# A change to a kernel

A Trainium2 kernel in raw Bass. Each change is traced through the code before it is run; then its result is given, and at the end why.

## The inputs

From the reference program:

~~~python
D_MODEL = 1024
BATCH = 1
SEQ = 512
DEPTH = 2
DEC_BATCH = 8
DEC_SEQ = 8
PAST_LEN = 4096
PAGE_SIZE = 128
D_MIX = D_MODEL
D_CONV = D_MIX // 4
CONV_WIDTH = 31
N_GDN_HEADS = 4
GDN_HEAD_DIM = D_MIX // (2 * N_GDN_HEADS)
D_GDN = N_GDN_HEADS * GDN_HEAD_DIM
GDN_CONV = 4
GDN_CHUNK = 64
D_LRU = D_MIX - D_CONV - D_GDN
N_LRU_BLOCKS = 4
LRU_BLOCK = D_LRU // N_LRU_BLOCKS
LRU_CONV = 4
LRU_C = 8.0
D_FF = 2816
N_EXPERTS = 8
TOP_K = 2
D_FF_EXPERT = 1408
MOE_BLOCK = 128
N_DENSE_LAYERS = (DEPTH + 1) // 2
N_MOE_LAYERS = DEPTH // 2
EPS = 1e-6
IN_SIZES = (D_CONV, D_CONV, 3 * D_GDN, D_GDN, N_GDN_HEADS, N_GDN_HEADS, D_LRU, D_LRU)
D_IN = sum(IN_SIZES)
kernel_name = 'hybrid_conv_gdn_rglru_adaln_step'
~~~

## The kernel

This version passes the check below. Parts that the changes do not touch are left out, as marked.

~~~python
from contextlib import ExitStack
import concourse.bass as bass
from concourse import mybir
F32 = mybir.dt.float32
U32 = mybir.dt.uint32
F32R = mybir.dt.float32r
ALU = mybir.AluOpType
ACT = mybir.ActivationFunctionType
AX_X = mybir.AxisListType.X
P = 128
L = 2
TP = 512
NB = 8
NS = 8
TS = NB * NS
T = TP + TS
HN = T // 2
HP = TP - HN
G9 = NB + 1
D = 1024
KD = D // P
M_ADA = 6 * KD
M_IN = 24
FF = 22
NE = 8
FE = 11
H = 4
WA = 31
WQ = 4
EPS = 1e-6
RING = 4
SLOT = FE * P
WK = KD * P
# ... lines 34 to 42 left out
ROUNDS = max(-(-min(T, 2 * T // (r + 1)) // CAPS[r]) for r in range(NE))
# ... lines 44 to 50 left out
CW = WQ - 1 + TP + NB * (WQ - 1 + NS)
# ... lines 52 to 57 left out
NCH = 5
C_ID, C_TRI, C_BTRI, C_BONE, C_BM, C_IOTA, C_LVL = 0, 128, 256, 320, 384, 392, 400
# ... lines 60 to 68 left out
    _n += _w
# ... lines 70 to 86 stand in the diff
        _f += _nf
        _t += _nt
LOG1P = [1.0 / (2 * i + 1) for i in range(9, 0, -1)]
def build(nc, io):
    ctx = ExitStack()
    with ctx:
        sb = lambda name, shape, dt=F32: ctx.enter_context(nc.sbuf_tensor(name, shape, dt))
# ... lines 94 to 96 left out
        ring_f = sb("ring", [P, RING3 * SLOT])
        RS = sb("RS", [P, T])
        EPSC = sb("EPSC", [P, 2])
        SQ = sb("SQ", [P, 2, T])
        CO = sb("CO", [P, C_END])
# ... lines 102 to 107 stand in the diff
        WAB = sb("WAB", [P, L, KD, 2 * H])
# ... lines 109 to 113 left out
        ABt = sb("ABt", [P, NCH, 2 * H])
        SM = sb("SM", [P, 16, NCH * H])
        LM = sb("LM", [P, L, 8, 2])
# ... lines 117 to 134 left out
        with ExitStack() as mixers:
            mixer_sb = lambda name, shape: mixers.enter_context(nc.sbuf_tensor(name, shape, F32))
            PJ = mixer_sb("PJ", [P, M_IN * CW])
            UA = mixer_sb("UA", [P, 2, CA])
            QC = mixer_sb("QC", [P, 12, T])
            XA = mixer_sb("XA", [P, 2, T])
            XL = mixer_sb("XL", [P, 2, T])
            SPR = mixer_sb("SPR", [P, H, P])
            SS = mixer_sb("SS", [P, NB, H, P])
            SC = mixer_sb("SC", [P, 2, NB, WA - 1])
# ... lines 145 to 151 stand in the diff
            HH, HL = split_sb("HH", [P, KD, T]), split_sb("HL", [P, KD, T])
# ... lines 153 to 160 left out
        RX = sb("RX", [P, RAW - RING, WK])
        UH, UL = sb("UH", [P, HIGHS, WK], F32R), sb("UL", [P, HIGHS, WK], F32R)
# ... lines 163 to 172 stand in the diff
        AF = hf[:, 0:2 * T].rearrange("p (b t) -> p b t", b=2)
# ... lines 174 to 189 left out
        ident, tri = CO[:, C_ID:C_ID + P], CO[:, C_TRI:C_TRI + P]
        btri, bone = CO[0:TS, C_BTRI:C_BTRI + TS], CO[0:TS, C_BONE:C_BONE + TS]
        bm, iota = CO[0:TS, C_BM:C_BM + NB], CO[:, C_IOTA:C_IOTA + NE]
# ... lines 193 to 208 stand in the diff
        S = {n: sem(n) for n in names}
# ... lines 210 to 215 stand in the diff
        L8 = [16 * len(range(s, F_ALL, RING)) for s in range(RING)] + [16 * len(range(s, B_FFN, RING3)) for s in range(RING3)] + [0]
        def wait_landed8(eng, rd, q):
            eng.wait_ge(landed8[q % RAW], rd * (16 * NE * NT // RAW) + (L8[q % RAW] + 16 * (q // RAW + 1)))
        free_m, free_s = [S["free_m0"], S["free_m1"]], [S["free_s0"], S["free_s1"]]
        block = ctx.enter_context(nc.Block())
        def slot_of(f0, s):
# ... lines 222 to 251 stand in the diff
                        sp.dma_start(pads, CO[:, 0:D].unsqueeze(1).broadcast_to([P, ROUNDS * TOT // P, D])).then_inc(S["xs_filled"], 16)
                stream(lambda j, s: io["w_out"][l, j * 4 + s], FILL["out", l], KD, 4)
# ... lines 254 to 258 left out
                if l % 2 == 0:
                    for hv in range(2):
                        for i in range(G3):
                            g = hv * G3 + i
                            src, w = (io["ffn_gu"][hv * 2 * FE + i], WK) if i < 2 * FE else (io["ffn_dn"][hv, i - 2 * FE], SLOT)
# ... lines 264 to 267 left out
                else:
# ... lines 269 to 272 left out
                    with sp.Fori(0, rounds) as rd:
                        for q in range(NE * NT):
# ... lines 275 to 282 left out
                            src = io["moe_gu"][expert[p], t] if t < 2 * FE else io["moe_dn"][expert[p], t - 2 * FE]
# ... lines 284 to 291 left out
        tg = lambda g: pair(wk(9 + g))
# ... lines 293 to 307 stand in the diff
                for a in range(2):
                    if 2 * c + a > 0:
                        pe.wait_ge(S["lru_t"], 4 * l + 2 * c + a)
                    mm(PB[5][:, 0:HN], WL[:, a, c, :], XL[:, c, 0:HN], start=True, stop=True)
# ... lines 312 to 317 stand in the diff
                    if r == 0:
                        pe.wait_ge(S["conv_a"], 2 * l + c + 1)
                        src = XA[:, c, :]
                    else:
                        pe.wait_ge(S["ln_sub"], 2 * (l + 1))
                        pe.wait_ge(S["ln_sq"], 2 * l + c + 1)
                        src = SQ[:, c, :]
                    mm(PB[5][:, 0:HN], ONES[:], src[:, 0:HN], start=(c == 0), stop=(c == 1))
                    end = mm(PB[6][:, 0:HN], ONES[:], src[:, HN:T], start=(c == 0), stop=(c == 1))
# ... lines 327 to 332 stand in the diff
            mm(PB[7][0:TS, 80:84], btri, g[0:TS, 16:20], start=True, stop=True)
            mm(PB[7][:, 84:100], ONES[:], g[:, 0:16], start=True, stop=True)
# ... lines 335 to 347 stand in the diff
            for hh in range(H):
                pe.wait_ge(S["l2_sq"], H * l + hh + 1)
                for n in range(NCH):
# ... lines 351 to 366 stand in the diff
# ... lines 367 to 395 left out
            for n in range(NCH):
# ... lines 397 to 424 left out
                z1 = sum(chunk(i)[2] for i in range(n + 1)) + len(LVL_ALL) * l
                pe.wait_ge(S["t_done"], 2 * z1)
# ... lines 427 to 438 stand in the diff
# ... lines 439 to 573 left out
        def moe_pe(pe, l):
# ... lines 575 to 577 left out
            pe.sem_inc(S["mw_used"], 1)
# ... lines 579 to 628 left out
            for n in range(NCH):
# ... lines 630 to 637 left out
                end.then_inc(S["cmb_pe"], 1)
        @block.tensor
        def _(pe):
# ... lines 641 to 647 stand in the diff
                    mm(PB[6][:, 0:HN], ONES[:], SQ[:, k % 2, HN:T], start=(k == 0), stop=(k == KD - 1)).then_inc(S["sq_used"], 1)
            def tile_mms(slot, b):
                for k in range(KD):
                    w = ring[:, slot, k * P:(k + 1) * P]
                    mm(PM[b][:, 0:HN], w, hT[:, k, 0:HN], start=(k == 0), stop=(k == KD - 1))
                    end = mm(PS[b][:, 0:HN], w, hT[:, k, HN:T], start=(k == 0), stop=(k == KD - 1))
                end.then_inc(S["w_used"], 1)
            def wait_free(b, count):
                pe.wait_ge(free_m[b], count)
                pe.wait_ge(free_s[b], count)
# ... lines 658 to 676 stand in the diff
                    rnd(j, False)
            for l in range(L):
                norm_sums(2 * l)
# ... lines 680 to 691 stand in the diff
# ... lines 692 to 696 left out
                end.then_inc(S["ab_pe"], 1)
                def z_tile(i):
                    wait_landed(pe, FILL["z", l], i, 0)
                    wait_free(i % 2, (TILE["z", l] + i) // 2)
                    tile_mms(slot_of(FILL["z", l], i), i % 2)
                mixer_pe(pe, l, z_tile)
                pe.wait_ge(S["ya_ready"], 2 * (l + 1))
# ... lines 704 to 709 left out
                else:
# ... lines 711 to 717 stand in the diff
            for i in range(12):
                act.wait_ge(S["conv_q"], 12 * l + i + 1)
# ... lines 720 to 728 stand in the diff
                    bias = LM[:, l, 6 + a, c:c + 1]
                    fn(lw(a)[:, c, 0:HN], PB[5][:, 0:HN], ACT.Tanh, scale=0.5, bias=bias)
                    fn(lw(a)[:, c, HN:T], PB[6][:, 0:HN], ACT.Tanh, scale=0.5, bias=bias).then_inc(S["lru_t"], 1)
# ... lines 732 to 753 left out
# ... lines 754 to 774 stand in the diff
            for fr in free_m + free_s:
                act.wait_ge(fr, (TILE["z", l] + M_Z) // 2)
            fn(pj[:, ZT:ZT + H, SO - TP:CW], pj[:, ZT:ZT + H, SO - TP:CW], ACT.Silu).then_inc(S["silu_z"], 1)
# ... lines 778 to 803 left out
            def norm_root(u):
# ... lines 805 to 808 left out
# ... lines 809 to 815 stand in the diff
            exp_pairs(0)
            for n in range(NCH):
# ... lines 818 to 845 left out
                fn(hT[:, 2:2 + H, tok], b4(3, P, m), ACT.Copy).then_inc(S["o_copied"], 1)
                if n < 4:
                    act.wait_ge(S["st_pe"], 4 * l + n + 1)
# ... lines 849 to 855 stand in the diff
                act.wait_ge(S["w3_used"], last_use)
            act.activation(high, raw, ACT.Copy).then_inc(S["wh_ready"], 1)
# ... lines 858 to 992 left out
        def _(act):
            fn = act.activation
            def squares(q):
# ... lines 996 to 1002 stand in the diff
                    if KD * q + k >= 2:
                        act.wait_ge(S["sq_used"], KD * q + k - 1)
                    fn(SQ[:, k % 2, :], xT[:, k, :], ACT.Square).then_inc(S["sq_ready"], 1)
            def root(q):
# ... lines 1007 to 1015 stand in the diff
                smp = row[:, SO:CW].rearrange("p (b c) -> p b c", c=WQ - 1 + NS)[:, :, WQ - 1:]
                fn(smp, pv_s(PS[b][:, HP:HN]), ACT.Copy).then_inc(free_s[b], 1)
            def modulate(q):
                l, w = q // 2, q % 2
                act.wait_ge(S["mod_done"], MOD_BATCH[q])
                for k in range(KD):
# ... lines 1022 to 1061 stand in the diff
                if l % 2 == 0:
# ... lines 1063 to 1067 left out
        def mixer_dve(dve, l, then, log1p_steps, modulation):
            t0 = TILE["in", l]
            for c in range(2):
                dve.wait_ge(free_s[c], t0 // 2 + 2)
                sv = lambda ap: ap.rearrange("p (b c) -> p b c", c=WQ - 1 + NS)[:, :, WQ - 1:]
                dve.scalar_tensor_tensor(UA[:, c, WA - 1:AO], pj[:, A_GATE + c, WQ - 1:SO], 1.0, pj[:, A_VAL + c, WQ - 1:SO], ALU.add, ALU.mult).then_inc(S["glu_ready"], 1)
# ... lines 1074 to 1080 stand in the diff
                    smp = src[:, so:].rearrange("p (b c) -> p b c", c=step)[:, :, k:k + NS]
# ... lines 1082 to 1115 left out
            b3 = lambda ap: ap.unsqueeze(1).broadcast_to([P, NCH, H])
# ... lines 1117 to 1124 stand in the diff
            dve.tensor_scalar(sm(2), sm(11), 0.5, 0.5, ALU.mult, ALU.add).then_inc(S["small_ready"], 1)
# ... lines 1126 to 1130 left out
                dve.scalar_tensor_tensor(XA[:, c, HN:T], PB[6][:, 0:HN], -1.0 / 256, XA[:, c, HN:T], ALU.mult, ALU.add).then_inc(S["ln_sub"], 1)
# ... lines 1132 to 1139 left out
            then(dve.tensor_tensor(sq, sq, ti, ALU.mult))
# ... lines 1141 to 1147 stand in the diff
            for c in range(2):
# ... lines 1149 to 1164 left out
            dve.sem_inc(S["ln_used"], 1)
# ... lines 1166 to 1171 left out
            dve.tensor_tensor(sm(7), sm(5), sm(4), ALU.subtract).then_inc(S["small_ready"], 1)
            dve.wait_ge(S["lru_scan"], 2 * (l + 1))
            dve.wait_ge(S["yc_sqrt"], 2 * (l + 1))
            then(dve.reciprocal(RS[:], RS[:]))
# ... lines 1176 to 1191 stand in the diff
            def decay_pairs(n):
# ... lines 1193 to 1229 left out
            for n in range(NCH):
                tok, m, levels = chunk(n)
                q = NCH * l + n
                col = lambda i, hh, rows=m: SM[0:rows, i, n * H + hh:n * H + hh + 1]
# ... lines 1234 to 1283 left out
                        dve.tensor_scalar(w4(7 + b % 2)[0:TS], w4(0)[0:TS], bm[:, b:b + 1], None, ALU.mult).then_inc(S["sm_mask"], 1)
# ... lines 1285 to 1290 left out
                dve.scalar_tensor_tensor(SS[:, b, hh, :], SS[:, b, hh, :], ELS[:, b, hh:hh + 1], b4(6 + b % 2)[:, hh, :], ALU.mult, ALU.add).then_inc(S["sm_upd"], 1)
# ... lines 1292 to 1299 left out
                dve.tensor_tensor(AL[:, pair, :], AF[:, pair % 2, :], f32(AH[:, pair, :]), ALU.subtract).then_inc(S["al_ready"], 1)
# ... lines 1301 to 1317 left out
                        dve.sem_inc(S["af_ready"], 1)
# ... lines 1319 to 1327 left out
                        dve.tensor_tensor(xm[:, TP:T], xm[:, TP:T], tmp, ALU.add).then_inc(S["x_ready"], 2)
        def moe_dve(dve, l, then):
# ... lines 1330 to 1342 left out
            dve.tensor_copy(ORD[:], EX[0:1, 6, :]).then_inc(S["nr_ready"], 1)
# ... lines 1344 to 1350 left out
            dve.scalar_tensor_tensor(NR[:], OV[0:1, 0:1], 1.0, OV[0:1, 1:2], ALU.add, ALU.add).then_inc(S["nr_ready"], 1)
# ... lines 1352 to 1367 left out
            dve.tensor_copy(ROWU[:], ROWF[:]).then_inc(S["nr_ready"], 1)
            rounds = dve.value_load(NR[0:1, 0:1], min_val=1, max_val=ROUNDS)
            dve.sem_inc(S["mw_low"], 1)
# ... lines 1371 to 1375 left out
                dve.tensor_tensor(UL[:, s, :], raw8(i % RAW), f32(UH[:, s, :]), ALU.subtract).then_inc(S["mw_low"], 1)
# ... lines 1377 to 1430 left out
            for n in range(NCH):
# ... lines 1432 to 1434 left out
# ... lines 1435 to 1441 stand in the diff
# ... lines 1442 to 1466 left out
            dve.tensor_tensor(G12[:, 0, :], MX[:, :, 1], MX[:, :, 0], ALU.subtract).then_inc(S["lam_abs"], 1)
# ... lines 1468 to 1479 left out
        def _(dve):
# ... lines 1481 to 1495 left out
# ... lines 1496 to 1505 stand in the diff
# ... lines 1506 to 1508 left out
                dve.sem_inc(S["mod_done"], 1)
# ... lines 1510 to 1526 left out
            def residual_at(l, b, m, g0):
# ... lines 1528 to 1532 left out
# ... lines 1533 to 1538 stand in the diff
            then(dve.memset(EPSC[:, 1:2], EPS * EPS * P))
# ... lines 1540 to 1546 left out
            dve.scalar_tensor_tensor(LM[:, :, 0, :], lam, -1.0, lam, ALU.mult, ALU.min).then_inc(S["lam_abs"], 1)
# ... lines 1548 to 1554 left out
            for l in range(L):
                norm_apply(2 * l)
                mixer_dve(dve, l, then, log1p_steps, modulation)
                f0 = FILL["out", l]
# ... lines 1559 to 1565 left out
                        dve.tensor_tensor(xm[:, TP:T], xm[:, TP:T], tmp, ALU.add).then_inc(S["x_ready"], 2)
# ... lines 1567 to 1574 left out
        def _(pool):
# ... lines 1576 to 1580 left out
            for l in range(L):
                if l > 0:
                    pool.wait_ge(S["out_states"], 16 * 7 * l)
# ... lines 1584 to 1597 stand in the diff
# ... lines 1598 to 1602 left out
                pool.sem_inc(S["pads_ready"], 1)
# ... lines 1604 to 1608 left out
                for i in range(14):
                    m = LRU_X + i if i < 2 else QKV + i - 2
                    pool.wait_ge(free_m[m % 2], (TILE["in", l] + m) // 2 + 1)
# ... lines 1612 to 1621 stand in the diff
                    rows = lambda ap: ap[0:m, :].unsqueeze(1).broadcast_to([m, H, m])
                    if n > 0:
# ... lines 1624 to 1630 stand in the diff
# ... lines 1631 to 1684 left out
    w_in = a["w_in"]
# ... lines 1686 to 1707 left out
        "w_ada": _tiles(np, a["w_ada"]).reshape(L * M_ADA, P, KD * P), "w_in": _tiles(np, w24).reshape(L, M_IN, P, KD * P),
# ... lines 1709 to 1718 left out
_OUT = {"y": (P, KD, T), "n_a": (L, P, 2, NB, WA - 1), "n_ap": (L, P, 2, WA - 1), "n_q": (L, P, 14, G9, WQ - 1),
        "n_l": (L, P, 2 * G9), "n_dp": (L, P, H, P), "n_d": (L, P, NB, H, P)}
def kernel(**inputs):
# ... lines 1722 to 1726 left out
    io = {k: nc.dram_tensor("in_" + k, v.shape, F32, kind="ExternalInput").ap() for k, v in arrays.items()}
    io.update({k: nc.dram_tensor("out_" + k, s, F32, kind="ExternalOutput").ap() for k, s in _OUT.items()})
# ... lines 1729 to 1741 left out
~~~

## The check

Each version is built for the chip and then run in the instruction-level simulator with its race detector on. The run must end, and the outputs must be finite and agree with the reference within bounds. A version can fail by a data race, a semaphore race, a deadlock, NaN or inf, wrong values, a read of memory that it has not written, or a refusal by the build. The simulator fills memory that was never written with NaN and refuses most reads of bytes that still belong to an earlier tile. The race detector takes semaphore waits and drains, with what follows from them, as order. Queue order serves between TensorE's matmuls and transposes, except in the row-tile case below; on another engine it does not order a compute instruction's write after an earlier compute instruction's read, whatever the distance. It also counts as data races, when nothing orders them, two engines on one PSUM bank and 32-partition quadrant, reads included; two matmuls from different row tiles of one tiling mode into one bank and quadrant; and two Pool instructions in which different Q7 cores both read or both write the same 16 partitions, the cores being counted from each operand's start partition. A wait on an engine's compute instruction covers its earlier compute instructions. Most reads of SBUF or PSUM bytes last written under another tensor's name are refused, padding included.

## Change 1, to the kernel above

~~~diff
--- before.py
+++ after.py
@@ -70,17 +70,19 @@
 PCOLS = _n
 M_Z = H
 M_CONV = M_IN - M_Z
-ADA_WITH, ADA_MID = (2, 1), (KD * 2, 0)
-ADA_FIRST = L * M_ADA - sum(ADA_WITH) * M_CONV - sum(ADA_MID)
-ADA_BATCH = (0, ADA_FIRST, ADA_FIRST + ADA_WITH[0] * M_CONV, L * M_ADA - ADA_WITH[1] * M_CONV, L * M_ADA)
+AG = 4
+ADA_WITH, ADA_MID = (2, 1), (5, 0)
+IN_ROUNDS = M_CONV // 4
+ADA_FIRST = L * M_ADA // AG - sum(ADA_WITH) * IN_ROUNDS - sum(ADA_MID)
+ADA_BATCH = (0, ADA_FIRST, ADA_FIRST + ADA_WITH[0] * IN_ROUNDS, L * M_ADA // AG - ADA_WITH[1] * IN_ROUNDS, L * M_ADA // AG)
 ADA0 = (ADA_BATCH[1], ADA_BATCH[3])
 IN_BATCH = (1, 3)
+ADA_AFTER = ((0, 2), (1,))
 MOD_BATCH = {0: 1, 1: 2, 2: 3, 3: 4}
 FILL, TILE = {}, {}
 _f = _t = 0
 for _l in range(L):
-    _stages = [("ada", ADA_FIRST, 0)] if _l == 0 else []
-    _stages += [("in", (1 + ADA_WITH[_l]) * M_CONV, M_CONV), ("z", M_Z, M_Z), ("mid", ADA_MID[_l], 0), ("out", KD, KD)]
+    _stages = [("in", M_CONV, M_CONV), ("z", M_Z, M_Z), ("out", KD, KD)]
     _stages += [("ffn", 0, 2 * G3)] if _l % 2 == 0 else []
     for _s, _nf, _nt in _stages:
         FILL[_s, _l], TILE[_s, _l] = _f, _t
@@ -102,6 +104,7 @@
         ONES = sb("ONES", [P, P])
         PA = sb("PA", [P, L, PCOLS])
         CT = sb("CT", [P, KD, G9])
+        CQ = sb("CQ", [P, KD, P // AG])
         MOD = sb("MOD", [P, L, M_ADA, G9])
         AM = sb("AM", [P, 2 * L, KD, G9])
         TMP = sb("TMP", [P, 2, TS])
@@ -145,7 +148,7 @@
             SCQ = mixer_sb("SCQ", [P, 14, NB, WQ - 1])
             NA = mixer_sb("NA", [P, 2, NB, WA - 1])
             NQ = mixer_sb("NQ", [P, 14, G9, WQ - 1])
-            MROW = mixer_sb("MROW", [G9, 2, P])
+            MROW = mixer_sb("MROW", [P, 2, P])
             WL = mixer_sb("WL", [P, 2, 2, P])
         with ExitStack() as dense:
             split_sb = lambda name, shape: dense.enter_context(nc.sbuf_tensor(name, shape, F32R))
@@ -163,10 +166,11 @@
         xs_d = nc.dram_tensor("moe_in", (ROUNDS * TOT, D), F32, kind="Internal").ap()
         ys_d = nc.dram_tensor("moe_out", (ROUNDS * TOT, D), F32, kind="Internal").ap()
         PB = [ctx.enter_context(nc.psum_tensor(f"PB{i}", [P, 512], F32)) for i in range(8)]
-        ROW = [PB[7 - b][0:G9, 0:P] for b in range(2)]
-        MID_ROW = [PB[2 * b][0:G9, 0:P] for b in range(2)]
+        ROW = [PB[7][:, (2 + b) * P:(3 + b) * P] for b in range(2)]
         PM, PS = [PB[0], PB[2]], [PB[1], PB[3]]
         pj = PJ[:, :].rearrange("p (m c) -> p m c", c=CW)
+        ada_buf = [SS[:].rearrange("p b h c -> p (b h c)").rearrange("p (s c) -> p s c", s=AG),
+                   QC[:].rearrange("p i t -> p (i t)")[:, 0:AG * WK].rearrange("p (s c) -> p s c", s=AG)]
         ring = ring_f[:, 0:RING * WK].rearrange("p (s c) -> p s c", s=RING)
         raw3 = lambda s, w: ring_f[:, s * SLOT:s * SLOT + w]
         hf = hT[:].rearrange("p k t -> p (k t)")
@@ -193,16 +197,16 @@
         lvl = lambda v, n: CO[0:n, C_LVL + v * P:C_LVL + v * P + n]
         par = lambda name, l, i=0, w=1: PA[:, l, PC[name][0] + i:PC[name][0] + i + w]
         pv_s = lambda ap: ap.rearrange("p (b s) -> p b s", s=NS)
-        names = """ab_gates ab_pe af_ready ah_ready al_ready bc_pe c_act cmb_pe cmb_ready cnt_pe
+        names = """ada_used ada_in0 ada_in1 ss_in ab_gates ab_pe af_ready ah_ready al_ready bc_pe c_act cmb_pe cmb_ready cnt_pe
             consts conv_a conv_l conv_q dd_exp dd_min dd_ready diag_ready dve_own eg_ready f_ready fg_ready free_m0 free_m1
             free_s0 free_s1 gc_pe gelu_ready glu_ready h_main h_mul h_small
             hh_ready hl_ready ht_pe htk_ready in_small kq_pe ks_copied ks_pe ks_tr kt_pe l2_pe l2_sq
-            l2_sqrt lam_abs lg_copied lg_pe lg_rows ln_done ln_mean ln_sq ln_sub ln_sum ln_used lru_g_pe
+            lam_abs lg_copied lg_pe lg_rows ln_done ln_mean ln_sq ln_sub ln_sum ln_used lru_g_pe
             lru_new lru_scan lru_sqrt lru_t lru_tz mat_pe ma_high ma_low ma_ready me_second me_silu me_sum me_up
-            mk_ready mod_done mod_pe moe_done mw_high mw_low mw_used new_states nr_ready
+            mk_ready mod_done mod_pe mw_high mw_low mw_used nr_ready
             o_copied o_pe on_pe on_scaled on_sq on_sqrt ones_ready out_done out_states p_copied p_pe pads_ready
             pool_own q_silu qg_ready r_ready rk_ready row_out rs_sqrt silu_z
-            sm_mask sm_pe sm_upd small_exp small_exp2 small_ready small_tanh sp_exp sp_zero sq_ready sq_used
+            sm_mask sm_pe sm_upd small_exp small_exp2 small_ready sp_exp sq_ready sq_used
             st_done st_pe states_in t_done t_pe tr_evac um_ready vn_copied vn_pe vt_pe w3_used
             w_used wh_ready wl_ready x_ready xg_high xg_in xg_pe xg_ready xs_in xs_filled y_ready ya_ready yb_ready yc_pe yc_ready yc_sq yc_sqrt
             ye_ready ye_stored""".split()
@@ -210,6 +214,7 @@
         landed = [sem(f"landed{i}") for i in range(RING)]
         landed3 = [sem(f"landed3_{i}") for i in range(RING3)]
         fb = [sem(f"bank_free{i}") for i in range(4)]
+        ada_in = [S["ada_in0"], S["ada_in1"]]
         landed8 = landed + landed3 + [sem("landed8_7")]
         back = [sem(f"back{n}") for n in range(NCH)]
         F_ALL = FILL["out", L - 1] + KD
@@ -222,30 +227,51 @@
             return (f0 + s) % RING
         def wait_landed(eng, f0, s, j):
             eng.wait_ge(landed[(f0 + s) % RING], (j + ((f0 + s) // RING + 1)) * 16)
+        X_DONE = {1: 2 * KD, 2: 6 * KD, 3: 8 * KD}
+        def wait_ada(eng, g, j, step):
+            if isinstance(j, int) and g < ADA_FIRST:
+                eng.wait_ge(ada_in[g % 2], 16 * AG * (g // 2 + 1))
+            else:
+                eng.wait_ge(ada_in[0], j * (16 * AG * step) + 16 * AG * (g + 1 - ADA_FIRST // 2))
         @block.sync
         def _(sp):
             first = (("consts", CO), ("params", PA), ("cT", CT), ("x", xT), ("wab", WAB), ("fnorm", FN), ("rw", RW), ("rb", RB))
             for name, dst in first:
                 sp.dma_start(dst[:], io[name]).then_inc(S["consts"], 16)
-            def stream(src, f0, nf, rnd, guard=True):
+            def w_load(src, f0, s, used):
+                if used is not None:
+                    sp.wait_ge(S["w_used"], used)
+                sp.dma_start(ring[:, slot_of(f0, s), :], src).then_inc(landed[slot_of(f0, s)], 16)
+            def stream(src, f0, nf, rnd):
                 with sp.Fori(0, nf // rnd) as j:
                     for s in range(rnd):
-                        if guard:
-                            sp.wait_ge(S["w_used"], j * rnd + (f0 + s - RING + 1))
-                        sp.dma_start(ring[:, slot_of(f0, s), :], src(j, s)).then_inc(landed[slot_of(f0, s)], 16)
+                        w_load(src(j, s), f0, s, j * rnd + (f0 + s - RING + 1))
+            def ada_load(tile0, buf, used):
+                if used is not None:
+                    sp.wait_ge(S["ada_used"], used)
+                for i in range(AG):
+                    sp.dma_start(ada_buf[buf][:, i, :], io["w_ada"][tile0 + i]).then_inc(ada_in[buf], 16)
             for l in range(L):
+                f0 = FILL["in", l]
                 if l == 0:
-                    stream(lambda j, s: io["w_ada"][s], 0, RING, RING, guard=False)
-                    stream(lambda j, s: io["w_ada"][j * RING + (RING + s)], RING, ADA_FIRST - RING, RING)
-                na = ADA_WITH[l]
-                def source(j, s):
-                    if s % (na + 1) == na:
-                        return io["w_in"][l, j * 4 + s // (na + 1)]
-                    return io["w_ada"][j * (4 * na) + (ADA0[l] + s // (na + 1) * na + s % (na + 1))]
-                stream(source, FILL["in", l], (na + 1) * M_CONV, 4 * (na + 1))
-                stream(lambda j, s: io["w_in"][l, M_CONV + s], FILL["z", l], M_Z, M_Z)
-                if ADA_MID[l]:
-                    stream(lambda j, s: io["w_ada"][j * 4 + (ADA_BATCH[2] + s)], FILL["mid", l], ADA_MID[l], 4)
+                    for g in range(ADA_FIRST):
+                        ada_load(g * AG, g % 2, g - 1 if g > 1 else None)
+                        if g % 2 == 1:
+                            for i in (g - 1, g):
+                                w_load(io["w_in"][0, i], 0, i, None)
+                else:
+                    for i in range(RING):
+                        w_load(io["w_in"][l, i], f0, i, f0 + i - RING + 1)
+                    sp.wait_ge(S["x_ready"], X_DONE[2 * l])
+                    sp.wait_ge(S["out_states"], 16 * 7 * l)
+                with sp.Fori(0, IN_ROUNDS) as j:
+                    for s in range(4):
+                        if s in ADA_AFTER[l]:
+                            i = ADA_AFTER[l].index(s)
+                            ada_load(j * (AG * ADA_WITH[l]) + AG * (ADA0[l] + i), 0, j * ADA_WITH[l] + (ADA0[l] + i))
+                        w_load(io["w_in"][l, j * 4 + (RING + s)], f0, RING + s, j * 4 + (f0 + s + 1))
+                for i in range(ADA_MID[l]):
+                    ada_load(AG * (ADA_BATCH[2] + i), 0, ADA_BATCH[2] + i)
                 if l == 0:
                     for dram in (xs_d, ys_d):
                         pads = dram.rearrange("(a p) d -> p a d", p=P)
@@ -293,15 +319,31 @@
         inv_t = lambda hh: tg(hh // 2)[:, 0, hh % 2, :]
         inv_tt = lambda hh: tg(hh // 2)[:, 1, hh % 2, :]
         LVL_ALL = [(n, v) for n in range(NCH) for v in range(chunk(n)[2])]
-        def ada_mms(pe, slot, b, row=None):
+        quads = ident.rearrange("p (q c) -> p q c", q=AG)[:, :, 0:G9]
+        def ada_mms(pe, buf, b):
             for k in range(KD):
-                end = pe.matmul((row or ROW)[b], CT[:, k, :], ring[:, slot, k * P:(k + 1) * P], start=(k == 0), stop=(k == KD - 1))
-            end.then_inc(S["w_used"], 1)
+                for i in range(AG):
+                    rows = slice(i * P // AG, (i + 1) * P // AG)
+                    end = pe.matmul(ROW[b][rows, :], CQ[:, k, :], ada_buf[buf][:, i, k * P:(k + 1) * P], start=(k == 0), stop=(k == KD - 1),
+                                    skip_group_check=True, tile_position=(0, i * P // AG))
+            end.then_inc(S["ada_used"], 1)
         def ada_turn(pe, b, done, col):
             pe.wait_ge(S["row_out"], done)
-            pe.matmul(PB[4][:, col], MROW[:, b, :], ident[0:G9, 0:G9], start=True, stop=True).then_inc(S["mod_pe"], 1)
+            pe.matmul(PB[4][:, col].rearrange("p (q c) -> p q c", q=AG), MROW[:, b, :], quads, start=True, stop=True).then_inc(S["mod_pe"], 1)
         def mixer_pe(pe, l, z_tile):
             mm = pe.matmul
+            def mid_turn(i):
+                if 0 <= i < ADA_MID[l]:
+                    g = ADA_BATCH[2] + i
+                    ada_turn(pe, g % 2, g + 1, slice(i * AG * G9, (i + 1) * AG * G9))
+            def mid(i):
+                mid_turn(i - 1)
+                if i < ADA_MID[l]:
+                    g = ADA_BATCH[2] + i
+                    if i == 0:
+                        pe.wait_ge(S["mod_done"], IN_BATCH[l] + 1)
+                    wait_ada(pe, g, 0, 0)
+                    ada_mms(pe, 0, g % 2)
             pe.wait_ge(S["conv_l"], 2 * (l + 1))
             pe.wait_ge(S["in_small"], 16 * 8 * (l + 1))
             for c in range(2):
@@ -312,6 +354,7 @@
                     mm(PB[6][:, 0:HN], WL[:, a, c, :], XL[:, c, HN:T], start=True, stop=True).then_inc(S["lru_g_pe"], 1)
                 if c == 0:
                     z_tile(0)
+                    mid(0)
             pe.wait_ge(S["lru_t"], 4 * (l + 1))
             for r in range(2):
                 for c in range(2):
@@ -327,6 +370,7 @@
                 end.then_inc(S["ln_sum"], 1)
                 if r == 0:
                     z_tile(1)
+                    mid(1)
             pe.wait_ge(S["small_ready"], 4 * l + 2)
             g = SM[:, 3, :]
             mm(PB[7][:, 64:80], tri, g[:, 0:16], start=True, stop=True)
@@ -335,13 +379,16 @@
             mm(PB[7][0:TS, 100:104], bone, g[0:TS, 16:20], start=True, stop=True)
             mm(PB[7][:, 104:136], ONES[0:TS, :], GSEL[:].rearrange("p b h -> p (b h)"), start=True, stop=True).then_inc(S["gc_pe"], 1)
             z_tile(2)
+            mid(2)
             z_tile(3)
+            mid(3)
             pe.wait_ge(S["ln_mean"], 2 * (l + 1))
             for c in range(2):
                 pe.wait_ge(S["yc_sq"], 2 * l + c + 1)
                 mm(PB[5][:, 0:HN], ONES[:], SQ[:, c, 0:HN], start=(c == 0), stop=(c == 1))
                 end = mm(PB[6][:, 0:HN], ONES[:], SQ[:, c, HN:T], start=(c == 0), stop=(c == 1))
             end.then_inc(S["yc_pe"], 1)
+            mid(4)
             for b in range(2):
                 pe.wait_ge(free_m[b], (TILE["z", l] + M_Z) // 2)
                 pe.wait_ge(free_s[b], (TILE["z", l] + M_Z) // 2)
@@ -351,16 +398,8 @@
                     tok, m, _ = chunk(n)
                     end = mm(PB[1][0:m, n * H + hh:n * H + hh + 1], SQ[:, hh % 2, tok], ONES[:, 0:1], start=True, stop=True)
                 end.then_inc(S["l2_pe"], 1)
-            for i in range(ADA_MID[l]):
-                if i == 0:
-                    pe.wait_ge(S["mod_done"], IN_BATCH[l] + 1)
-                wait_landed(pe, FILL["mid", l], i, 0)
-                ada_mms(pe, slot_of(FILL["mid", l], i), i % 2, MID_ROW)
-                if i > 0:
-                    ada_turn(pe, (i - 1) % 2, ADA_BATCH[2] + i, slice((i - 1) * G9, i * G9))
-                if i == ADA_MID[l] - 1:
-                    ada_turn(pe, i % 2, ADA_BATCH[2] + i + 1, slice(i * G9, (i + 1) * G9))
-            pe.wait_ge(S["l2_sqrt"], 2 * (l + 1))
+            mid_turn(ADA_MID[l] - 1)
+            pe.wait_ge(S["small_exp2"], 6 * l + 2)
             pe.wait_ge(S["yc_sqrt"], 2 * (l + 1))
             pe.wait_ge(S["q_silu"], 12 * (l + 1))
             b4 = lambda i, rows=P, w=P: PB[i][0:rows, 0:H * w].rearrange("p (h c) -> p h c", h=H)
@@ -427,12 +466,12 @@
                 pe.wait_ge(S["dd_ready"], q + 1)
                 if n < 4:
                     if n == 0:
-                        pe.wait_ge(S["sp_zero"], l + 1)
+                        pe.wait_ge(S["rk_ready"], 2 * (l + 1))
                     for hh in range(H):
                         end = mm(b4(1, m)[:, hh, :], kT(hh), SPR[:, hh, :], start=True, stop=True)
                     end.then_inc(S["ks_pe"], 1)
                 else:
-                    pe.wait_ge(S["states_in"], 16 * 5 * (l + 1))
+                    pe.wait_ge(S["ss_in"], 32 * (l + 1))
                     for hh in range(H):
                         if hh == 2:
                             norm_sum(0)
@@ -641,7 +680,7 @@
             mm = pe.matmul
             def norm_sums(q):
                 if q == 0:
-                    pe.wait_ge(S["ones_ready"], 2)
+                    pe.wait_ge(S["ones_ready"], 3)
                 for k in range(KD):
                     pe.wait_ge(S["sq_ready"], KD * q + k + 1)
                     mm(PB[5][:, 0:HN], ONES[:], SQ[:, k % 2, 0:HN], start=(k == 0), stop=(k == KD - 1))
@@ -658,19 +697,20 @@
             def gemm(l, stage, nt):
                 f0, t0 = FILL[stage, l], TILE[stage, l]
                 na = ADA_WITH[l] if stage == "in" else 0
-                per = 1 + na
+                after = ADA_AFTER[l] if stage == "in" else ()
                 def rnd(j, peeled):
                     for s in range(4):
-                        for i in range(na):
-                            wait_landed(pe, f0, per * s + i, j * per)
-                            ada_mms(pe, slot_of(f0, per * s + i), (na * s + i) % 2)
-                        wait_landed(pe, f0, per * s + na, j * per)
+                        wait_landed(pe, f0, s, j)
                         if not (peeled and t0 + s < 2):
                             wait_free(s % 2, j * 2 + (t0 + s) // 2)
-                        tile_mms(slot_of(f0, per * s + na), s % 2)
-                        for i in range(na):
-                            n = na * s + i
-                            ada_turn(pe, n % 2, j * (4 * na) + (ADA0[l] + n + 1), bass.ds(j * (4 * na * G9) + n * G9, G9))
+                        tile_mms(slot_of(f0, s), s % 2)
+                        if s in after:
+                            i = after.index(s)
+                            wait_ada(pe, ADA0[l] + i, j, na)
+                            ada_mms(pe, 0, (s // 2) % 2)
+                        elif s - 1 in after:
+                            i = after.index(s - 1)
+                            ada_turn(pe, (s // 2) % 2, j * na + (ADA0[l] + i + 1), bass.ds(j * (na * AG * G9) + i * AG * G9, AG * G9))
                 if t0 == 0:
                     rnd(0, True)
                 with pe.Fori(1 if t0 == 0 else 0, nt // 4) as j:
@@ -680,12 +720,12 @@
                 if l == 0:
                     pe.wait_ge(S["c_act"], 1)
                     pe.wait_ge(S["rs_sqrt"], 2)
-                    for i in range(ADA_FIRST):
-                        wait_landed(pe, 0, i, 0)
-                        ada_mms(pe, i % RING, i % 2)
-                        if i > 0:
-                            ada_turn(pe, (i - 1) % 2, i, slice((i - 1) * G9, i * G9))
-                    ada_turn(pe, i % 2, i + 1, slice(i * G9, (i + 1) * G9))
+                    for g in range(ADA_FIRST):
+                        wait_ada(pe, g, 0, 0)
+                        ada_mms(pe, g % 2, g % 2)
+                        if g > 0:
+                            ada_turn(pe, (g - 1) % 2, g, slice((g - 1) * AG * G9, g * AG * G9))
+                    ada_turn(pe, g % 2, g + 1, slice(g * AG * G9, (g + 1) * AG * G9))
                 pe.wait_ge(S["h_main"], KD * (2 * l + 1))
                 pe.wait_ge(S["h_small"], 2 * l + 1)
                 gemm(l, "in", M_CONV)
@@ -711,7 +751,7 @@
                     router_pe(pe, l)
                     moe_pe(pe, l)
             norm_sums(2 * L)
-        def mixer_act(act, l, z_out, row_out):
+        def mixer_act(act, l, z_out, mid_row):
             fn = act.activation
             for fr in free_m + free_s:
                 act.wait_ge(fr, TILE["z", l] // 2)
@@ -720,9 +760,9 @@
                 fn(QC[:, i, :], QC[:, i, :], ACT.Silu).then_inc(S["q_silu"], 1)
             act.wait_ge(S["ab_gates"], l + 1)
             fn(SM[:, 1, :], SM[:, 0, :], ACT.Exp).then_inc(S["small_exp"], 1)
-            fn(SM[:, 11, :].rearrange("p (n h) -> p n h", h=H), ABt[:, :, 0:H], ACT.Tanh, scale=0.5).then_inc(S["small_tanh"], 1)
-            fn(SM[:, 12, 0:H], par("a_log", l, 0, H), ACT.Exp).then_inc(S["small_tanh"], 1)
-            act.wait_ge(S["new_states"], l + 1)
+            fn(SM[:, 11, :].rearrange("p (n h) -> p n h", h=H), ABt[:, :, 0:H], ACT.Tanh, scale=0.5).then_inc(S["small_exp"], 1)
+            fn(SM[:, 12, 0:H], par("a_log", l, 0, H), ACT.Exp).then_inc(S["small_exp"], 1)
+            act.wait_ge(S["pads_ready"], 2 * (l + 1))
             for c in range(2):
                 for a in range(2):
                     act.wait_ge(S["lru_g_pe"], 4 * l + 2 * c + a + 1)
@@ -754,21 +794,20 @@
             act.wait_ge(S["ln_used"], l + 1)
             fn(RS[:, 0:HN], PB[5][:, 0:HN], ACT.Sqrt, scale=1.0 / 256, bias=EPSC[:, 0:1]).then_inc(S["yc_sqrt"], 1)
             fn(RS[:, HN:T], PB[6][:, 0:HN], ACT.Sqrt, scale=1.0 / 256, bias=EPSC[:, 0:1]).then_inc(S["yc_sqrt"], 1)
+            mid_row(4)
             for hh in range(H):
                 act.wait_ge(S["q_silu"], 12 * l + H + hh + 1)
                 if hh >= 2:
                     act.wait_ge(S["l2_pe"], H * l + hh - 1)
                 fn(SQ[:, hh % 2, :], QC[:, H + hh, :], ACT.Square).then_inc(S["l2_sq"], 1)
             act.wait_ge(S["l2_pe"], H * (l + 1))
-            fn(SM[:, 13, 0:16], PB[1][:, 0:16], ACT.Sqrt, bias=EPSC[:, 0:1]).then_inc(S["l2_sqrt"], 1)
-            fn(SM[0:TS, 13, 16:20], PB[1][0:TS, 16:20], ACT.Sqrt, bias=EPSC[0:TS, 0:1]).then_inc(S["l2_sqrt"], 1)
+            fn(SM[:, 13, 0:16], PB[1][:, 0:16], ACT.Sqrt, bias=EPSC[:, 0:1]).then_inc(S["small_exp2"], 1)
+            fn(SM[0:TS, 13, 16:20], PB[1][0:TS, 16:20], ACT.Sqrt, bias=EPSC[0:TS, 0:1]).then_inc(S["small_exp2"], 1)
             act.wait_ge(S["small_ready"], 4 * l + 3)
             fn(SM[:, 6, :], SM[:, 4, :], ACT.Exp).then_inc(S["small_exp2"], 1)
             fn(SM[:, 8, :], SM[:, 7, :], ACT.Exp).then_inc(S["small_exp2"], 1)
             fn(SM[:, 9, :], SM[:, 5, :], ACT.Exp).then_inc(S["small_exp2"], 1)
             fn(ELS[:], ELS[:], ACT.Exp).then_inc(S["small_exp2"], 1)
-            for i in range(ADA_MID[l]):
-                row_out(i % 2, FILL["mid", l] + i + 1, MID_ROW)
             for c in range(2):
                 act.wait_ge(S["ln_done"], 2 * l + c + 1)
                 fn(hT[:, c, :], XA[:, c, :], ACT.Silu, scale=par("ln_a_g", l, c), bias=par("ln_a_b", l, c)).then_inc(S["ya_ready"], 1)
@@ -809,7 +848,7 @@
                 else:
                     act.wait_ge(S["yc_ready"], 2 * (l + 1))
                 fn(root, bank[:, 0:w], ACT.Sqrt, scale=1.0 / P, bias=EPSC[:, 1:2]).then_inc(S["on_sqrt"], 1)
-            act.wait_ge(S["rk_ready"], l + 1)
+            act.wait_ge(S["rk_ready"], 2 * l + 1)
             exp_decay(0)
             scaled(0, 1, w4(1), 2, S["vt_pe"])
             scaled(0, 0, w4(0), 8, S["kt_pe"])
@@ -849,7 +888,6 @@
                     scaled(n + 1, 0, w4(0), 8, S["kt_pe"])
             norm_squares(4)
             norm_root(4)
-        X_DONE = {1: 2 * KD, 2: 6 * KD, 3: 8 * KD}
         def split_high(act, raw, high, s, g, last_use):
             act.wait_ge(landed3[s], g[1])
             if last_use is not None:
@@ -996,7 +1034,7 @@
                 if q == 0:
                     act.wait_ge(S["consts"], 8 * 16)
                 elif q == 2 * L:
-                    act.wait_ge(S["moe_done"], 1)
+                    act.wait_ge(S["cmb_ready"], NCH)
                 for k in range(KD):
                     if 0 < q < 2 * L:
                         act.wait_ge(S["x_ready"], X_DONE[q] - 2 * (KD - 1 - k))
@@ -1007,9 +1045,9 @@
                 act.wait_ge(S["sq_used"], KD * (q + 1))
                 fn(RS[:, 0:HN], PB[5][:, 0:HN], ACT.Sqrt, scale=1.0 / D, bias=EPSC[:, 0:1]).then_inc(S["rs_sqrt"], 1)
                 fn(RS[:, HN:T], PB[6][:, 0:HN], ACT.Sqrt, scale=1.0 / D, bias=EPSC[:, 0:1]).then_inc(S["rs_sqrt"], 1)
-            def row_out(b, used, row=None):
-                act.wait_ge(S["w_used"], used)
-                fn(MROW[:, b, :], (row or ROW)[b], ACT.Copy).then_inc(S["row_out"], 1)
+            def row_out(b, used):
+                act.wait_ge(S["ada_used"], used)
+                fn(MROW[:, b, :], ROW[b], ACT.Copy).then_inc(S["row_out"], 1)
             def tile_out(row, b):
                 fn(row[:, WQ - 1:WQ - 1 + HN], PM[b][:, 0:HN], ACT.Copy).then_inc(free_m[b], 1)
                 fn(row[:, WQ - 1 + HN:SO], PS[b][:, 0:HP], ACT.Copy)
@@ -1022,40 +1060,44 @@
                     act.wait_ge(S["h_mul"], KD * q + k + 1)
                     fn(hT[:, k, 0:TP], hT[:, k, 0:TP], ACT.Identity, scale=AM[:, q, k, 0:1], bias=MOD[:, l, 3 * KD * w + k, 0:1]).then_inc(S["h_main"], 1)
             act.wait_ge(S["consts"], 8 * 16)
-            act.wait_ge(S["ones_ready"], 2)
-            fn(CT[:], CT[:], ACT.Silu).then_inc(S["c_act"], 1)
+            act.wait_ge(S["ones_ready"], 3)
+            fn(CQ[:, :, 0:G9], CT[:], ACT.Silu).then_inc(S["c_act"], 1)
             act.wait_ge(S["lam_abs"], 1)
             fn(LM[:, :, 1, :], LM[:, :, 0, :], ACT.Exp).then_inc(S["sp_exp"], 1)
             for l in range(L):
                 squares(2 * l)
                 root(2 * l)
                 if l == 0:
-                    for i in range(ADA_FIRST):
-                        row_out(i % 2, i + 1)
+                    for g in range(ADA_FIRST):
+                        row_out(g % 2, g + 1)
                 modulate(2 * l)
                 f0 = FILL["in", l]
-                act.wait_ge(S["pads_ready"], l + 1)
+                act.wait_ge(S["pads_ready"], 2 * l + 1)
                 na = ADA_WITH[l]
-                per = na + 1
+                def rows_after(s, j):
+                    if s in ADA_AFTER[l]:
+                        row_out((s // 2) % 2, j * na + (ADA0[l] + ADA_AFTER[l].index(s) + 1))
                 for s in range(4):
-                    for i in range(na):
-                        row_out((na * s + i) % 2, f0 + per * s + i + 1)
-                    act.wait_ge(S["w_used"], f0 + per * (s + 1))
+                    act.wait_ge(S["w_used"], f0 + s + 1)
                     func = ACT.Copy if s < 2 else ACT.Tanh
                     smp = pj[:, s, SO:CW].rearrange("p (b c) -> p b c", c=WQ - 1 + NS)[:, :, WQ - 1:]
                     fn(pj[:, s, WQ - 1:WQ - 1 + HN], PM[s % 2][:, 0:HN], func, scale=0.5).then_inc(free_m[s % 2], 1)
                     fn(pj[:, s, WQ - 1 + HN:SO], PS[s % 2][:, 0:HP], func, scale=0.5)
                     fn(smp, pv_s(PS[s % 2][:, HP:HN]), func, scale=0.5).then_inc(free_s[s % 2], 1)
-                with act.Fori(1, M_CONV // RING) as j:
-                    for s in range(RING):
-                        for i in range(na):
-                            row_out((na * s + i) % 2, j * (4 * per) + (f0 + per * s + i + 1))
-                        act.wait_ge(S["w_used"], j * (4 * per) + (f0 + per * (s + 1)))
-                        tile_out(PJ[:, bass.ds((j * RING + s) * CW, CW)], s % 2)
+                    rows_after(s, 0)
+                with act.Fori(1, IN_ROUNDS) as j:
+                    for s in range(4):
+                        act.wait_ge(S["w_used"], j * 4 + (f0 + s + 1))
+                        tile_out(PJ[:, bass.ds((j * 4 + s) * CW, CW)], s % 2)
+                        rows_after(s, j)
                 def z_out(i):
                     act.wait_ge(S["w_used"], FILL["z", l] + i + 1)
                     tile_out(PJ[:, (ZT + i) * CW:(ZT + i + 1) * CW], i % 2)
-                mixer_act(act, l, z_out, row_out)
+                    mid_row(i)
+                def mid_row(i):
+                    if i < ADA_MID[l]:
+                        row_out((ADA_BATCH[2] + i) % 2, ADA_BATCH[2] + i + 1)
+                mixer_act(act, l, z_out, mid_row)
                 squares(2 * l + 1)
                 root(2 * l + 1)
                 modulate(2 * l + 1)
@@ -1074,7 +1116,7 @@
                 us = UA[:, c, AO:CA].rearrange("p (b c) -> p b c", c=WA - 1 + NS)[:, :, WA - 1:]
                 dve.scalar_tensor_tensor(us, sv(pj[:, A_GATE + c, SO:CW]), 1.0, sv(pj[:, A_VAL + c, SO:CW]), ALU.add, ALU.mult).then_inc(S["glu_ready"], 1)
             dve.wait_ge(S["glu_ready"], 4 * (l + 1))
-            dve.wait_ge(S["pads_ready"], l + 1)
+            dve.wait_ge(S["pads_ready"], 2 * l + 1)
             def conv(dst, src, so, width, w, bias, last_sem):
                 step = width - 1 + NS
                 for k in range(width):
@@ -1117,8 +1159,7 @@
             then(dve.tensor_tensor(v3(10), ABt[:, :, H:2 * H], b3(par("dt_bias", l, 0, H)), ALU.add))
             dve.scalar_tensor_tensor(sm(0), sm(10), -1.0, sm(10), ALU.mult, ALU.min).then_inc(S["ab_gates"], 1)
             then(dve.tensor_scalar(sm(10), sm(10), 0.0, None, ALU.max))
-            dve.wait_ge(S["small_exp"], l + 1)
-            dve.wait_ge(S["small_tanh"], 2 * (l + 1))
+            dve.wait_ge(S["small_exp"], 3 * (l + 1))
             log1p_steps(sm(3), sm(1), sm(13), sm(14), sm(10))
             then(dve.tensor_tensor(v3(3), v3(3), b3(SM[:, 12, 0:H]), ALU.mult))
             then(dve.tensor_scalar(sm(3), sm(3), -1.0, None, ALU.mult))
@@ -1141,7 +1182,7 @@
             a0 = tz[:, :, TP:T].rearrange("p c (b s) -> p c b s", s=NS)[:, :, :, 0]
             b0 = sq[:, :, TP:T].rearrange("p c (b s) -> p c b s", s=NS)[:, :, :, 0]
             t0_ = SN[:, 0:2 * NB].rearrange("p (c b) -> p c b", c=2)
-            dve.wait_ge(S["states_in"], 16 * 5 * (l + 1))
+            dve.wait_ge(S["states_in"], 16 * 3 * (l + 1))
             then(dve.tensor_tensor(t0_, a0, ST[:].rearrange("p (c b) -> p c b", c=2), ALU.mult))
             then(dve.tensor_tensor(b0, b0, t0_, ALU.add))
             then(dve.memset(a0, 0.0))
@@ -1176,16 +1217,16 @@
             for c in range(2):
                 dve.scalar_tensor_tensor(hT[:, 6 + c, :], hs[:, c, :], par("lru_norm", l, c), RS[:], ALU.mult, ALU.mult).then_inc(S["yc_ready"], 1)
             dve.wait_ge(S["yc_ready"], 2 * (l + 1))
-            dve.wait_ge(S["small_exp2"], 4 * (l + 1))
+            dve.wait_ge(S["small_exp2"], 6 * (l + 1))
             dve.scalar_tensor_tensor(sm(15), sm(2), -1.0, sm(6), ALU.mult, ALU.mult).then_inc(S["small_ready"], 1)
-            dve.wait_ge(S["l2_sqrt"], 2 * (l + 1))
-            dve.wait_ge(S["small_exp2"], 4 * (l + 1))
+            dve.wait_ge(S["small_exp2"], 6 * l + 2)
+            dve.wait_ge(S["small_exp2"], 6 * (l + 1))
             then(dve.reciprocal(sm(13), sm(13)))
             then(dve.tensor_tensor(sm(8), sm(8), sm(13), ALU.mult))
             then(dve.tensor_tensor(sm(14), sm(2), sm(13), ALU.mult))
             dve.tensor_tensor(sm(15), sm(15), sm(13), ALU.mult).then_inc(S["rk_ready"], 1)
-            dve.wait_ge(S["rk_ready"], l + 1)
-            dve.memset(SPR[:], 0.0).then_inc(S["sp_zero"], 1)
+            dve.wait_ge(S["rk_ready"], 2 * l + 1)
+            dve.memset(SPR[:], 0.0).then_inc(S["rk_ready"], 1)
             if ADA_MID[l]:
                 modulation(2)
             b4 = lambda i, rows=P, w=P: PB[i][0:rows, 0:H * w].rearrange("p (h c) -> p h c", h=H)
@@ -1435,7 +1476,7 @@
                 if n > 0:
                     combined(dve, l, then, n - 1)
             combined(dve, l, then, NCH - 1)
-            dve.sem_inc(S["moe_done"], 1)
+            dve.sem_inc(S["cmb_ready"], 1)
         def combined(dve, l, then, n):
             dve.wait_ge(S["cmb_pe"], n + 1)
             banks = [PB[2 * (n % 2) + c][:, :].rearrange("p (k t) -> p k t", k=4) for c in range(2)]
@@ -1496,10 +1537,11 @@
             def modulation(b):
                 dve.wait_ge(S["mod_pe"], ADA_BATCH[b + 1])
                 for l in range(L):
-                    lo, hi = max(ADA_BATCH[b], l * M_ADA), min(ADA_BATCH[b + 1], (l + 1) * M_ADA)
+                    first, last = AG * ADA_BATCH[b], AG * ADA_BATCH[b + 1]
+                    lo, hi = max(first, l * M_ADA), min(last, (l + 1) * M_ADA)
                     if lo < hi:
                         w = hi - lo
-                        tiles = PB[4][:, (lo - ADA_BATCH[b]) * G9:(hi - ADA_BATCH[b]) * G9].rearrange("p (m g) -> p m g", g=G9)
+                        tiles = PB[4][:, (lo - first) * G9:(hi - first) * G9].rearrange("p (m g) -> p m g", g=G9)
                         lo -= l * M_ADA
                         then(dve.tensor_tensor(MOD[:, l, lo:lo + w], tiles, par("b_ada", l, lo, w).unsqueeze(2).broadcast_to([P, w, G9]), ALU.add))
                 for q in [q for q in range(2 * L) if MOD_BATCH[q] == b + 1]:
@@ -1533,6 +1575,7 @@
                 dve.tensor_tensor(pv_s(tmp), pv_s(PS[b][:, HP:HN]), gm[:, 1:G9].unsqueeze(2).broadcast_to([P, NB, NS]), ALU.mult).then_inc(free_s[b], 1)
                 return xm, tmp
             dve.memset(ONES[:], 1.0).then_inc(S["ones_ready"], 1)
+            dve.memset(CQ[:], 0.0).then_inc(S["ones_ready"], 1)
             dve.memset(SM[:], 0.0).then_inc(S["ones_ready"], 1)
             then(dve.memset(ABt[:], 0.0))
             then(dve.memset(EPSC[:, 0:1], EPS))
@@ -1584,14 +1627,12 @@
                     pool.wait_ge(S["x_ready"], X_DONE[2 * l])
                 for dst, nm in ((SC[:], "st_a"), (SCQ[:], "st_q"), (ST[:], "st_l")):
                     pool.dma_start(dst, io[nm][l]).then_inc(S["states_in"], 16)
-                for h2 in range(2):
-                    pool.dma_start(SS[:, 4 * h2:4 * h2 + 4], io["st_d"][l, :, 4 * h2:4 * h2 + 4]).then_inc(S["states_in"], 16)
                 then(pool.memset(WL[:], 0.0))
                 for a, nm in enumerate(("lru_w_a", "lru_w_i")):
                     for b in range(4):
                         o = 64 * (b % 2)
                         pool.dma_start(WL[o:o + 64, a, b // 2, o:o + 64], io[nm][l, b]).then_inc(S["in_small"], 16)
-                pool.wait_ge(S["states_in"], 16 * 5 * (l + 1))
+                pool.wait_ge(S["states_in"], 16 * 3 * (l + 1))
                 pads = pj[:, :, SO:CW].rearrange("p m (b c) -> p m b c", c=WQ - 1 + NS)[:, :, :, 0:WQ - 1]
                 then(pool.memset(pj[:, :, 0:WQ - 1], 0.0))
                 then(pool.memset(pads, 0.0))
@@ -1612,10 +1653,13 @@
                     pool.wait_ge(free_s[m % 2], (TILE["in", l] + m) // 2 + 1)
                     then(pool.tensor_copy(NQ[:, i, 0, :], pj[:, m, TP:SO]))
                     then(pool.tensor_copy(NQ[:, i, 1:G9, :], pj[:, m, SO:CW].rearrange("p (b c) -> p b c", c=WQ - 1 + NS)[:, :, NS:]))
-                pool.sem_inc(S["new_states"], 1)
+                pool.sem_inc(S["pads_ready"], 1)
                 pool.dma_start(io["n_q"][l], NQ[:]).then_inc(S["out_states"], 16)
                 pool.wait_ge(S["lru_new"], l + 1)
                 pool.dma_start(io["n_l"][l], SN[:]).then_inc(S["out_states"], 16)
+                pool.wait_ge(S["ada_used"], ADA_BATCH[3 + l])
+                for h2 in range(2):
+                    pool.dma_start(SS[:, 4 * h2:4 * h2 + 4], io["st_d"][l, :, 4 * h2:4 * h2 + 4]).then_inc(S["ss_in"], 16)
                 def diagonals(n):
                     m = chunk(n)[1]
                     col = lambda i: SM[0:m, i, n * H:(n + 1) * H].unsqueeze(2).broadcast_to([m, H, m])
@@ -1624,7 +1668,7 @@
                         pool.wait_ge(S["mat_pe"], NCH * l + n)
                     then(pool.tensor_tensor(diag_g[0:m, :, 0:m], rows(tri if n < 4 else btri), col(3), ALU.mult))
                     pool.tensor_tensor(diag_b[0:m, :, 0:m], rows(ident[:, 0:m]), col(14), ALU.mult).then_inc(S["diag_ready"], 1)
-                pool.wait_ge(S["rk_ready"], l + 1)
+                pool.wait_ge(S["rk_ready"], 2 * l + 1)
                 diagonals(0)
                 for n in range(NCH):
                     tok, m, _ = chunk(n)
~~~

### Trace

1. The hunks, in order.
 - Constants: AG=4, ADA_* now count groups of four w_ada tiles; the "ada" and "mid" FILL stages go.
 - CQ [P,8,32] is added; MROW becomes 128 partitions.
 - ROW is two column ranges of PB[7]; MID_ROW (PB[0], PB[2]) goes; ada_buf is views of SS and QC.
 - Semaphores ada_used, ada_in0, ada_in1, ss_in appear; l2_sqrt, small_tanh, new_states, sp_zero, moe_done fold into others.
 - The sync queue has new ada_load and w_load calls and order.
 - PE: ada_mms on four column tiles, ada_turn on all 128 rows, mid() spread through the mixer, gemm with ADA_AFTER, first phase per group.
 - ACT: row_out on ada_used, mid_row in z_out, rows_after, merged counts.
 - DVE: merged waits, memset of CQ, modulation scaled by AG.
 - Pool: SS load moved late, waiting on ada_used.

2. Constants. L*M_ADA = 96, so 24 groups; IN_ROUNDS = 20/4 = 5; ADA_FIRST = 24 - 15 - 5 = 4; ADA_BATCH = (0,4,14,19,24); ADA0 = (4,19). Layer 0 takes 2 groups in each of 5 rounds (4..13), mid takes 14..18, layer 1 takes 19..23. PB[4] holds at most 10*36 = 360 columns, inside 512. The counts agree.

3. Storage. Is SS large enough for a group? NB*H*P = 4096 floats, and AG*WK = 4096. QC has 12*576 = 6912 floats. CQ costs 1024 bytes per partition. The views keep the names SS and QC, so no bytes change name.

4. CQ and MROW contents. `dve.memset(CQ[:], 0.0)` is the second ones_ready increment; ACT waits for 3 before it writes `CQ[:, :, 0:G9]`. Columns 9..31 stay zero, so the matmul of 32 stationary columns writes all 32 partitions of each quadrant, and row_out copies 128 finite rows. `quads` picks ident columns 32q..32q+8, giving [P,4,9] against an output of 36 columns. Those values are right.

5. Operand rules. `tile_position=(0, i * P // AG)` matches output starts 0, 32, 64, 96; the contraction uses all 128 rows, so these are column tiles of one row tile. Four column tiles may share a bank on different quadrants, and each `start` clears only its own quadrant, as the Trainium skill's PSUM page states. The interleaved k loops are therefore sound.

6. Load counts. Group 0 and 2 fill ada_in0 to 64 and 128; 1 and 3 fill ada_in1 likewise. Group 4 waits for ada_in[0] >= 64*(5-2) = 192, the third load of buffer 0. Group 2's load waits ada_used >= 1, group 3's >= 2, group 4's >= 4. Middle trip, j=2, s=2: load waits 2*2+5 = 9, which is groups 0..8 used before group 9. Last, group 23: waits 23. The full increments are reached one load at a time, so no count is met by another load.

7. Ring. In layer 0 the four w_in fills are issued with g=1 and g=3, unguarded into fresh slots; afterwards the wait is j*4 + s + 1, and fill 4 waits w_used >= 1. ADA no longer uses the ring, so FILL agrees.

8. First phase on PB[7], by hand. PE runs, for g = 0: `wait_ada(pe, g, 0, 0)`, then `ada_mms(pe, g % 2, g % 2)`, writing PB[7][:, 256:384] and raising ada_used to 1. For g = 1 it runs `wait_ada` (ada_in1 >= 64, a DMA count) and then ada_mms into PB[7][:, 384:512]. Only after that comes `ada_turn`, whose `pe.wait_ge(S["row_out"], done)` has done = 1.
 ACT runs `row_out(0, 1)`: it waits ada_used >= 1 and copies ROW[0], which is PB[7][:, 256:384] on all partitions.
 Does anything put that read before group 1's matmuls? Their waits are ada_in1 only, and that load is issued with `used` None, so it depends on neither ACT nor row_out. ACT's wait is for 1, not 2, so the read is not placed after them either. The columns differ but the bank and all four quadrants are the same.
 The removed `ROW = [PB[7 - b]...]` used banks 7 and 6, so this overlap used to fall in two banks. The Trainium skill says that a TensorE write and a ScalarE read in one bank and quadrant collide even on disjoint columns. The same pair returns for g=2 against row_out of group 1, and for g=3 against group 2.

9. Does the in-gemm share this? In layer 0, ada_mms follows tile 0 and ada_turn follows tile 1, before the next ada_mms after tile 2; row_out is awaited between. For layer 1 the turn at s=2 precedes the next round's group. At the phase change, the last `ada_turn` waits row_out >= 4. These writes are ordered after the reads.

10. mid(). gc matmuls write PB[7] columns 64..135; then `z_tile(2)` and `mid(2)` write PB[7] again. Between them PE waits for a z landing, frees of earlier z tiles, row_out 16 and ada_in. None of the printed waits names a reader of the gc results. The reader's lines are left out, so this is only a second, likely conflict.

11. Merged semaphores. small_exp gets 3 per layer from ACT and is awaited at 3*(l+1). small_exp2 has two square roots first, then four, so 6*l+2 and 6*(l+1) fit. rk_ready has two from DVE in order: 2*l+1 and 2*(l+1). pads_ready has two from Pool: 2*l+1, then 2*(l+1). cmb_ready's other increments are left out.

12. SS reload. Pool waits ada_used >= 19 for l=0 and 24 for l=1, after every PE read of SS as a buffer; PE reads states after ss_in >= 32*(l+1). Layer 1's ada loads wait out_states >= 112 first. DVE's QC writes come after tiles that PE computes behind the first phase, so buffer 1 is done. No cycle appears: ada loads wait on PE groups that precede them.

13. Weighing. The fault met first is in step 8: before the first projection, ACT's copy of ROW[0] and PE's matmuls of group 1 share bank 7 with no order, whatever the schedule. The suspected conflict of step 10 comes later. The values themselves look right, and no printed line points to a hang or refusal. The forecast is a PSUM bank data race.

Verdict before the run: it fails with a data race (chance of passing: 4 in 100).

### Result

The version failed with a data race.

~~~text
PsumBankConflict: PSUM bank conflict (core 0): Activation READ(PB7) and the earlier PE WRITE(PB7) both use PSUM bank 7, partitions 0-31, and nothing orders them: the earlier instruction is PE instruction #61 and engine Activation is only synchronized with PE instructions through #48.
Prior Instruction I-2812 :  PE Matmult out=[dt.float32@PB7_set+384:[[512, 32], [1, 128]]] in=[dt.float32@QC_set+384:[[6912, 128], [1, 128]], dt.float32@CQ_set+96:[[256, 128], [1, 32]]] start_tensor_calc=False stop_tensor_calc=False tile_size=(128, 32) tile_position=(0, 0) 
Current Instruction I-12373 : ACT Activation wait:S[ada_used]>=1 out=[dt.float32@MROW_set:[[256, 128], [1, 128]]] in=[dt.float32@PB7_set+256:[[512, 128], [1, 128]], 0, 1, 0] func=ActivationFunctionType.Copy  update:S[row_out]++1
~~~

## Trying a fix

Step 8 found this fault: Activation instruction I-12373 is row_out's copy of ROW[0], and PE's #61 is a matmul of group 1, both in PB7. A repair must place every ada_mms after the previous copy, and this one, for step 10's likely twin in mid(), also takes the rows out of bank 7.

~~~diff
--- before.py
+++ after.py
@@ -167,5 +167,5 @@
         ys_d = nc.dram_tensor("moe_out", (ROUNDS * TOT, D), F32, kind="Internal").ap()
         PB = [ctx.enter_context(nc.psum_tensor(f"PB{i}", [P, 512], F32)) for i in range(8)]
-        ROW = [PB[7][:, (2 + b) * P:(3 + b) * P] for b in range(2)]
+        ROW = [PB[4][:, 3 * P:4 * P] for b in range(2)]
         PM, PS = [PB[0], PB[2]], [PB[1], PB[3]]
         pj = PJ[:, :].rearrange("p (m c) -> p m c", c=CW)
@@ -722,8 +722,8 @@
                     pe.wait_ge(S["rs_sqrt"], 2)
                     for g in range(ADA_FIRST):
+                        if g > 0:
+                            ada_turn(pe, (g - 1) % 2, g, slice((g - 1) * AG * G9, g * AG * G9))
                         wait_ada(pe, g, 0, 0)
                         ada_mms(pe, g % 2, g % 2)
-                        if g > 0:
-                            ada_turn(pe, (g - 1) % 2, g, slice((g - 1) * AG * G9, g * AG * G9))
                     ada_turn(pe, g % 2, g + 1, slice(g * AG * G9, (g + 1) * AG * G9))
                 pe.wait_ge(S["h_main"], KD * (2 * l + 1))
~~~

Each group's matmuls now follow a turn that awaited the previous row_out, as in gemm and mid(). Turns fill at most 360 columns of PB[4], so columns 384 to 511 are free. DVE reads that bank only in modulation while a layer's groups run; h_main or mod_done puts the next group after it. The main risk is a left-out line that uses PB[4] near the mixer's start, or mid(0)'s wait for mod_done closing a cycle. Passing is likelier than not. Chance of passing: 66 in 100.

The patched version gave wrong values.

~~~text
output 0 (1, 512, 1024): relative error 7.700e-01 (under 2e-2 is asked for); farthest at (0, 340, 453): 87.32815551757812 for -63.391300201416016
output 1 (8, 8, 1024): relative error 7.526e-01 (under 2e-2 is asked for); farthest at (6, 1, 662): -93.5676040649414 for 24.723939895629883
output 2 (2, 1, 30, 256): relative error 2.688e-06 (under 2e-2 is asked for); farthest at (1, 0, 1, 206): -2.8241257667541504 for -2.8241405487060547
output 3 (2, 1, 3, 1536): relative error 1.985e-06 (under 2e-2 is asked for); farthest at (1, 0, 0, 614): -2.043858051300049 for -2.0438714027404785
output 4 (2, 1, 4, 128, 128): relative error 6.031e-06 (under 2e-2 is asked for); farthest at (1, 0, 3, 12, 62): 0.8898535966873169 for 0.8898359537124634
output 5 (2, 1, 3, 256): relative error 2.004e-06 (under 2e-2 is asked for); farthest at (1, 0, 0, 193): 1.3177040815353394 for 1.3176918029785156
[cut]
~~~

### A second try, on top of the first

The run shows the bank fault gone; another slip that it hid appears. Outputs 2 to 5 agree at positions of layer 1, so the first modulation of that layer is sound, while outputs 0 and 1 are off by about 0.75. In gemm for l=1, ADA_AFTER[1] is (1,). At s=1 ada_mms takes (1 // 2) % 2 = 0, and rows_after copies to MROW[0]. At s=2 ada_turn takes (s // 2) % 2 = 1 and turns MROW[1], last written by group 17 in mid(). Groups 19 to 23, layer 1's rows 28 to 47, so all become group 17's. Layer 0 turns at s=1 and s=3, where both formulas agree. The turn's index has to come from the earlier step, s - 1; changing it alone leaves layer 0 as it is.

~~~diff
--- before.py
+++ after.py
@@ -711,5 +711,5 @@
                         elif s - 1 in after:
                             i = after.index(s - 1)
-                            ada_turn(pe, (s // 2) % 2, j * na + (ADA0[l] + i + 1), bass.ds(j * (na * AG * G9) + i * AG * G9, AG * G9))
+                            ada_turn(pe, ((s - 1) // 2) % 2, j * na + (ADA0[l] + i + 1), bass.ds(j * (na * AG * G9) + i * AG * G9, AG * G9))
                 if t0 == 0:
                     rnd(0, True)
~~~

Layer 1 then turns the buffer that row_out has just filled; layer 0 keeps 0 and 1. The next copy into MROW[0] waits for ada_used of the following group, which PE raises after the turn that read the buffer, so no race is added. Counts and columns stay the same. The last run already ended without a race or hang; what remains is a further value slip in a left-out part of the last layer. Chance of passing: 93 in 100.

The patched version passed the check.

The run confirms the turn's index: outputs 0 and 1 are right with it (the patched version was not run on a chip). Both faults are cured.

No run tested the move to `PB[4]` alone. It answers step 10's clash, a guess at left-out lines, as is "DVE reads that bank only in modulation".

"must place every ada_mms after the previous copy" is false: alternating banks would do, as PB[7] and PB[6] did in the first phase. One bank gives up that overlap.

## Why change 1 failed

The rule comes from the check: two engines may not use one PSUM bank and quadrant unordered, reads included. Before the change, `ROW = [PB[7 - b][0:G9, 0:P] for b in range(2)]` gave successive rows two banks, and a row returned to its bank only after a turn had waited for the copy of the row before it there.

The second rule: the writer and the reader of a double buffer must use the same half for the same row. Before the change both used `n % 2` or `(na * s + i) % 2` for one row.

On a chip (not run) the Trainium skill's PSUM page says that a TensorE write and a ScalarE read on one bank and quadrant collide even at disjoint columns, raising an error and mostly returning wrong data to the reader.

The trace in hindsight. The forecast was right. Step 8 decided it, and the message bears out its pair, its wait for 1 and its bank.

Step 13 is false: "The values themselves look right". Step 9 checked the order of the turns in layer 1, not the buffer index, and the first try's run gave wrong values in outputs 0 and 1. The patched version takes the index from `s - 1` and passed.

Step 10 is false where it says that `z_tile(2)` writes PB[7]: `tile_mms` writes only `PM[b]` and `PS[b]`, which are PB[0] to PB[3], so of the two only `mid(2)` returns to bank 7. The clash that step 10 suspects rested on left-out readers of the gc results and stays open for the failing version; the patched version keeps its rows in PB[4], so its `mid(2)` does not write bank 7.

To carry over. When double-buffered PSUM rows are packed into one bank and the same quadrants, check that something orders the next group's matmuls against the other engine's copy of the last; disjoint columns do not separate them. When the slots that use a buffer change, recompute the buffer index of writer and reader for every layer.
